# A change to a kernel

A Trainium2 kernel in Tile. Each change is traced through the code before it is run; then its result is given, and at the end why.

## The inputs

From the reference program:

~~~python
D_MODEL = 1024
BATCH = 1
SEQ = 1024
DEPTH = 1
HEAD_DIM = 64
W_FOX = (D_MODEL * 3 // 8) // HEAD_DIM * HEAD_DIM
N_HEADS_FOX = W_FOX // HEAD_DIM
CONV_CH = D_MODEL // 4
W_DIL = D_MODEL - W_FOX - CONV_CH
N_HEADS_DIL = W_DIL // HEAD_DIM
DILATION_PAIRS = ((128, 1), (512, 4), (2048, 16))
CONV_K = 31
FFN_CONV_K = 3
D_FF = ((8 * D_MODEL // 3 + 127) // 128) * 128
Q_BLOCK = 128
EPS = 1e-6
OFF_QA = 0
OFF_KA = OFF_QA + W_FOX
OFF_VA = OFF_KA + W_FOX
OFF_FA = OFF_VA + W_FOX
OFF_QB = OFF_FA + N_HEADS_FOX
OFF_KB = OFF_QB + W_DIL
OFF_VB = OFF_KB + W_DIL
OFF_GV = OFF_VB + W_DIL
OFF_GG = OFF_GV + CONV_CH
N_IN = OFF_GG + CONV_CH
kernel_name = 'hybrid_fox_dilated_conformer_convffn'
_first_inputs = setup_inputs
_narrow_inputs = setup_inputs
~~~

The reference program's inputs, by name, type and shape:

~~~text
x: float32 [1, 1024, 1024]
ln1_g: float32 [1, 1024]
w_in: float32 [1, 1024, 2822]
b_forget: float32 [1, 6]
g_out_fox: float32 [1, 384]
g_out_dil: float32 [1, 384]
conv_w: float32 [1, 31, 256]
conv_b: float32 [1, 256]
cnorm_g: float32 [1, 256]
cnorm_b: float32 [1, 256]
w_o: float32 [1, 1024, 1024]
ln2_g: float32 [1, 1024]
w_up: float32 [1, 1024, 5632]
ffn_conv_w: float32 [1, 3, 5632]
ffn_conv_b: float32 [1, 5632]
w_down: float32 [1, 2816, 1024]
g_final: float32 [1024]
~~~

## The kernel

This version passes the check below.

~~~python
from contextlib import ExitStack, nullcontext
import concourse.bass as bass
import concourse.tile as tile
from concourse import mybir
from concourse._compat import with_exitstack
F32 = mybir.dt.float32
F32R = mybir.dt.float32r
BF16 = mybir.dt.bfloat16
AF = mybir.ActivationFunctionType
ALU = mybir.AluOpType
PSUM = bass.MemoryType.PSUM
P = 128
S = 1024
D = 1024
DT = D // P
NT = S // P
HALF = 512
NFOX = 6
NPAIR = 3
DFF = 2816
NFF = DFF // P
EPS = 1e-6
W0, W1, W2, W3 = 1.0, 0.4, 1.4, 2.0
BIG = 1e30
NOUT1 = 8
N2 = 0
FE = (0, 6, 5, 4)
ORD = (1, 6, 7, 5, 4, 2, 3)
PARTS = ((0, 1, 2), (3, 4, 5), (6, 7, 8))
NPR = 9
SPOS, TPOS = 3, 1
LAST = 2 * NPR
NL = NFF - LAST
C_LN1, C_LN2, C_GF, C_GFOX, C_GDIL = 0, 8, 16, 24, 27
C_CB, C_CNG, C_CNB, C_CW = 30, 32, 34, 36
C_FW = C_CW + 62
C_FB = C_FW + 3 * 44
C_BF = C_FB + 44
N_PAR = C_BF + NFOX
@with_exitstack
def hybrid_trunk(ctx: ExitStack, tc: tile.TileContext, xT, par, win, wvf, wo, wup, wdn,
                 tri, ident, dtab, outT):
    nc = tc.nc
    V, A, G, T = nc.vector, nc.scalar, nc.gpsimd, nc.tensor
    cp = ctx.enter_context(tc.tile_pool(name="cp", bufs=1))
    wp = ctx.enter_context(tc.tile_pool(name="wp", bufs=4))
    ap_ = ctx.enter_context(tc.tile_pool(name="ap", bufs=16))
    dram = ctx.enter_context(tc.tile_pool(name="dram", bufs=1, space=bass.MemoryType.DRAM))
    A.preload_act_table_set("natural_log_exp_and_others")
    prm = cp.tile([P, N_PAR], F32, name="prm")
    onf = cp.tile([P, P], F32, name="onf")
    V.memset(onf, 1.0)
    epst = cp.tile([P, 1], F32, name="epst")
    V.memset(epst, EPS)
    def ln_exp_set():
        tc.keep_in_program_order(A.preload_act_table_set("natural_log_exp_and_others"))
    def col(c):
        return prm[:, c:c + 1]
    def act_tile(name, dt=F32R):
        return ap_.tile([P, S], dt, tag="act", name=name, bufs=16)
    def pair_tile(name, shape=None, dt=F32R):
        return ap_.tile(shape or [P, S], dt, tag="pair", name=name, bufs=8)
    def load_w(src, kt, name, hi_eng=None, lo_eng=None):
        with tc.high_priority():
            raw = wp.tile([P, 4, P], F32, tag="raw", name=f"raw_{name}", bufs=2)
            nc.sync.dma_start(raw[:, 0:kt, :], src)
            hi = wp.tile([P, 4, P], F32R, tag="wh", name=f"wh_{name}", bufs=3)
            lo = wp.tile([P, 4, P], F32R, tag="wl", name=f"wl_{name}", bufs=3)
            if hi_eng is G:
                G.tensor_scalar(hi[:, 0:kt], raw[:, 0:kt], 1.0, 0.0, op0=ALU.mult, op1=ALU.add)
            elif hi_eng is V:
                V.tensor_copy(hi[:, 0:kt], raw[:, 0:kt])
            else:
                A.copy(hi[:, 0:kt], raw[:, 0:kt])
            (lo_eng or G).tensor_sub(lo[:, 0:kt], raw[:, 0:kt], hi[:, 0:kt].bitcast(F32))
        return [(hi[:, j, :], lo[:, j, :]) for j in range(kt)]
    def load_chunk(src, kt, name, **kw):
        w = []
        for k0 in range(0, kt, 4):
            n = min(4, kt - k0)
            w += load_w(src[:, k0:k0 + n, :], n, f"{name}_{k0}", **kw)
        return w
    def mm3(ps, w, x, sl, first, last):
        wh, wl = w
        xh, xl = x
        T.matmul(ps, lhsT=wh, rhs=xh[:, sl], start=first, stop=False)
        T.matmul(ps, lhsT=wh, rhs=xl[:, sl], start=False, stop=False)
        T.matmul(ps, lhsT=wl, rhs=xh[:, sl], start=False, stop=last)
    def mm_gen(ps, ws, xs, sl):
        n = len(ws)
        for i in range(n):
            mm3(ps, ws[i], xs[i], sl, i == 0, i == n - 1)
            yield
    def drain(gen):
        for _ in gen:
            pass
    def mm_all(ps, ws, xs, sl):
        drain(mm_gen(ps, ws, xs, sl))
    def colsum(ps, *srcs):
        for n, o in enumerate(srcs):
            T.matmul(ps, lhsT=onf, rhs=o, start=n == 0, stop=n == len(srcs) - 1)
    def rsqrt(out, ps, n_mean, v, t):
        V.tensor_scalar(v, ps, 1.0 / n_mean, EPS, op0=ALU.mult, op1=ALU.add)
        A.activation(t, v, AF.Ln)
        A.activation(out, t, AF.Exp, scale=-0.5)
        V.tensor_mul(t, out, out)
        V.tensor_mul(t, t, v)
        V.tensor_scalar(t, t, -0.5, 1.5, op0=ALU.mult, op1=ALU.add)
        V.tensor_mul(out, out, t)
    HS = [slice(0, HALF), slice(HALF, S)]
    with ExitStack() as cb_:
        bp = cb_.enter_context(tc.tile_pool(name="bp", bufs=1))
        g1c = bp.tile([P, DT], F32, name="g1c")
        A.dma_start(g1c, par[:, C_LN1:C_LN1 + DT])
        A.dma_start(prm, par)
        idf = bp.tile([P, P], F32, name="idf")
        A.dma_start(idf, ident)
        trf = bp.tile([P, P], F32, name="trf")
        A.dma_start(trf, tri)
        idb = bp.tile([P, P], BF16, name="idb")
        mkb = bp.tile([P, P], BF16, name="mkb")
        ps1 = cb_.enter_context(tc.tile_pool(name="ps1", bufs=2, space=PSUM))
        def sp_tile(name, shape=None, dt=F32):
            return bp.tile(shape or [P, S], dt, tag="sp", name=name, bufs=4)
        def y_tile(name):
            return bp.tile([P, S], F32, tag="y", name=name, bufs=4)
        def mm_ps(name, n=HALF):
            return ps1.tile([P, HALF], F32, tag="mm", name=name, bufs=2)
        def s_ps(name):
            return ps1.tile([P, HALF], F32, tag="s", name=name, bufs=3)
        def pt_ps(name):
            return ps1.tile([P, HALF], F32, tag="pt", name=name, bufs=2)
        def half_rsqrt(out, ps, n_mean, name):
            v = bp.tile([P, HALF], F32, tag="ph", name=f"{name}v", bufs=2)
            t = bp.tile([P, HALF], F32, tag="pl", name=f"{name}t", bufs=2)
            rsqrt(out, ps, n_mean, v, t)
        w_first = [load_chunk(win[c], 8, f"w{c}", hi_eng=G if c == 12 else None) if False else None
                   for c in ()]
        order = (12, 14, 13, 15)
        xs = []
        acc = bp.tile([P, S], F32, tag="cbA", name="xacc", bufs=1)
        wq = [[], []]
        gps = [[mm_ps("gv0a"), mm_ps("gv0b")], [s_ps("gg0a"), s_ps("gg0b")]]
        sq = None
        for k in range(DT):
            xr = sp_tile(f"xr{k}")
            xh, xl = act_tile(f"xh{k}"), act_tile(f"xl{k}")
            parts = HS if k == 0 else [slice(0, S)]
            for n, sl in enumerate(parts):
                with tc.high_priority():
                    nc.sync.dma_start(xr[:, sl], xT[k][:, sl])
                if k in (0, 4):
                    for c in range(2) if k else (n,):
                        wq[c] += load_w(win[order[c]][:, k:k + 4, :], 4, f"w{order[c]}_{k}", hi_eng=G if k else V)
            for sl in parts:
                A.activation(xh[:, sl], xr[:, sl], AF.Identity, scale=g1c[:, k:k + 1])
                V.scalar_tensor_tensor(xl[:, sl], xr[:, sl], g1c[:, k:k + 1], xh[:, sl].bitcast(F32),
                                       op0=ALU.mult, op1=ALU.subtract)
            xs.append((xh, xl))
            for c in range(2):
                for i in range(2):
                    mm3(gps[c][i], wq[c][k], xs[k], HS[i], k == 0, k == DT - 1)
            if k == 0:
                A.activation(acc, xr, AF.Square)
            else:
                if k % 2 == 1:
                    sq = bp.tile([P, 2, S], F32, tag="VS", name=f"sq{k}", bufs=3)
                A.activation(sq[:, k % 2], xr, AF.Square)
                V.tensor_add(acc, acc, sq[:, k % 2])
        r1b = cp.tile([P, S], F32, tag="rb", name="r1b", bufs=1)
        for i in range(2):
            ps = pt_ps(f"r1ps{i}")
            colsum(ps, acc[:, HS[i]])
            half_rsqrt(r1b[:, HS[i]], ps, D, f"r1{i}")
        V.tensor_copy(idb, idf)
        V.tensor_scalar(mkb, trf, -BIG, BIG, op0=ALU.mult, op1=ALU.add)
        r1c = bp.tile([P, NT], F32, name="r1c")
        rps = pt_ps("r1cps")
        for t in range(NT):
            T.transpose(rps[:, 32 * t:32 * t + 32], r1b[0:32, P * t:P * t + P], idf[0:32, 0:32])
        V.tensor_copy(r1c, rps[:, 0:32 * NT].rearrange("p (t c) -> p t c", c=32)[:, :, 0])
        us = [y_tile(f"gv{c}") for c in range(2)]
        gsg = [y_tile(f"gg{c}") for c in range(2)]
        for i in range(2):
            A.copy(us[0][:, HS[i]], gps[0][i])
            V.tensor_copy(gsg[0][:, HS[i]], gps[1][i])
        V.tensor_mul(us[0], us[0], r1b)
        V.tensor_mul(gsg[0], gsg[0], r1b)
        yc = [bp.tile([P, S], F32, tag=f"yc{c}", name=f"yc{c}") for c in range(2)]
        def gates1():
            for dst, wi in ((us[1], 13), (gsg[1], 15)):
                w = load_chunk(win[wi], 8, f"w{wi}")
                for i in range(2):
                    ps = mm_ps(f"g{wi}_{i}")
                    mm_all(ps, w, xs, HS[i])
                    V.tensor_mul(dst[:, HS[i]], ps, r1b[:, HS[i]])
        def gate_mul(c):
            A.activation(gsg[c], gsg[c], AF.Sigmoid)
            ln_exp_set()
            V.tensor_mul(us[c], us[c], gsg[c])
        wv = []
        for g in range(4):
            raw = sp_tile(f"wvr{g}", [P, 2, 390])
            nc.sync.dma_start(raw, wvf[g])
            hi = pair_tile(f"wvh{g}", [P, 2, 390])
            lo = pair_tile(f"wvl{g}", [P, 2, 390])
            A.copy(hi, raw)
            (G if g % 2 else V).tensor_sub(lo, raw, hi.bitcast(F32))
            wv += [(hi[:, j, :], lo[:, j, :]) for j in range(2)]
        fg = bp.tile([P, NT, NFOX], F32, name="fg")
        VS = [bp.tile([P, NT, 4, 64], F32R, tag="VS", name=f"VS{p}", bufs=3) for p in range(NPAIR)]
        for t in range(NT):
            ps = mm_ps(f"vps{t}")
            sl = slice(P * t, P * t + P)
            for k in range(DT):
                (wh, wl), (xh, xl) = wv[k], xs[k]
                T.matmul(ps[:, 0:390], lhsT=xh[:, sl], rhs=wh, start=k == 0, stop=False)
                T.matmul(ps[:, 0:390], lhsT=xh[:, sl], rhs=wl, start=False, stop=False)
                T.matmul(ps[:, 0:390], lhsT=xl[:, sl], rhs=wh, start=False, stop=k == DT - 1)
            vf = bp.tile([P, 390], F32, tag="ev", name=f"vf{t}", bufs=2)
            A.activation(vf, ps[:, 0:390], AF.Identity, scale=r1c[:, t:t + 1])
            for p in range(NPAIR):
                src = vf[:, P * p:P * p + P].rearrange("p (h d) -> p h d", d=64)
                A.copy(VS[p][:, t, 0::3, :], src)
                G.tensor_sub(VS[p][:, t, 1:3, :], src, VS[p][:, t, 0::3, :].bitcast(F32))
            G.tensor_add(fg[:, t, :], vf[:, 384:390], prm[:, C_BF:C_BF + NFOX])
        def proj_q(pr, out):
            QA, QB = pair_tile(f"QA{pr}"), pair_tile(f"QB{pr}")
            out["Q"] = (QA, QB)
            w = load_chunk(win[pr if pr < 3 else pr + 3], 8, f"wq{pr}")
            for i in range(2):
                ps = mm_ps(f"qps{pr}_{i}")
                yield from mm_gen(ps, w, xs, HS[i])
                qs = bp.tile([P, HALF], F32, tag="ev", name=f"qs{pr}_{i}", bufs=2)
                V.scalar_tensor_tensor(qs, ps, -0.125, r1b[:, HS[i]], op0=ALU.mult, op1=ALU.mult)
                h = HS[i]
                A.copy(QA[0:64, h], qs[0:64])
                A.copy(QB[64:128, h], qs[64:128])
                G.tensor_sub(QA[64:128, h], qs[0:64], QA[0:64, h].bitcast(F32))
                G.tensor_sub(QB[0:64, h], qs[64:128], QB[64:128, h].bitcast(F32))
        def proj_k(pr, out):
            KA = pair_tile(f"KA{pr}")
            if pr in (2, 4):
                kk = bp.tile([P, 2, S], F32R, tag="VS", name=f"KBL{pr}", bufs=3)
                KB, KL = kk[:, 0, :], kk[:, 1, :]
            else:
                KB, KL = pair_tile(f"KB{pr}"), pair_tile(f"KL{pr}")
            out["K"], out["KL"] = (KA, KB), KL
            w = load_chunk(win[pr + 3 if pr < 3 else pr + 6], 8, f"wk{pr}")
            for i in range(2):
                ps = mm_ps(f"kps{pr}_{i}")
                for n, _ in enumerate(mm_gen(ps, w, xs, HS[i])):
                    yield
                    if i == 0 and n == 3:
                        out.pop("late", lambda: None)()
                ks = bp.tile([P, HALF], F32, tag="ev", name=f"ks{pr}_{i}", bufs=2)
                V.tensor_mul(ks, ps, r1b[:, HS[i]])
                h = HS[i]
                A.copy(KA[0:64, h], ks[0:64])
                A.copy(KB[64:128, h], ks[64:128])
                G.tensor_scalar(KA[64:128, h], ks[0:64], 1.0, 0.0, op0=ALU.mult, op1=ALU.add)
                G.tensor_scalar(KB[0:64, h], ks[64:128], 1.0, 0.0, op0=ALU.mult, op1=ALU.add)
                V.tensor_sub(KL[0:64, h], ks[0:64], KA[0:64, h].bitcast(F32))
                V.tensor_sub(KL[64:128, h], ks[64:128], KB[64:128, h].bitcast(F32))
        def proj_v(pr, out):
            VSp = bp.tile([P, NT, 4, 64], F32R, tag="VS", name=f"VS{pr}", bufs=3)
            out["V"] = VSp
            w = load_chunk(win[13 + pr], 8, f"wv{pr}")
            vss = []
            def turn_v(i, vs):
                tp = pt_ps(f"vtp{pr}_{i}")
                for j in range(4):
                    T.transpose(tp[:, P * j:P * j + P], vs[:, P * j:P * j + P], idf)
                src = tp.rearrange("p (t h d) -> p t h d", t=4, d=64)
                hi = VSp[:, 4 * i:4 * i + 4, 0::3, :]
                A.copy(hi, src)
                V.tensor_sub(VSp[:, 4 * i:4 * i + 4, 1:3, :], src, hi.bitcast(F32))
            for i in range(2):
                ps = mm_ps(f"vtps{pr}_{i}")
                yield from mm_gen(ps, w, xs, HS[i])
                vs = bp.tile([P, HALF], F32, tag="ev", name=f"vs{pr}_{i}", bufs=2)
                V.tensor_mul(vs, ps, r1b[:, HS[i]])
                if i == 1:
                    turn_v(0, vss[0])
                vss.append(vs)
            out["late"] = lambda: turn_v(1, vss[1])
        def proj(pr, out):
            yield from proj_q(pr, out)
            if pr >= 3:
                yield from proj_v(pr, out)
            else:
                out["V"] = VS[pr]
            yield from proj_k(pr, out)
        def attention(pr, a, bias, fox, y):
            Q, K, KL, VSp = a["Q"], a["K"], a["KL"], a["V"]
            steps = [(i, h) for i in range(NT // 2) for h in range(2)]
            ws = {}
            def scores(n):
                i, h = steps[n]
                ro = slice(64 * h, 64 * h + 64)
                nm = f"{pr}_{i}_{h}"
                ws[n] = []
                for j in range(2):
                    qi = 2 * i + j
                    nk = P * (qi + 1)
                    qsl = slice(P * qi, nk)
                    w = sp_tile(f"w{nm}_{j}")
                    mn = None
                    for c0 in range(0, nk, HALF):
                        m = min(HALF, nk - c0)
                        ks = slice(c0, c0 + m)
                        ps = s_ps(f"s{nm}_{j}_{c0}")
                        diag = fox and c0 + m == nk
                        T.matmul(ps[:, 0:m], lhsT=Q[h][:, qsl], rhs=K[h][:, ks], start=True, stop=False)
                        T.matmul(ps[:, 0:m], lhsT=Q[h][ro, qsl], rhs=KL[ro, ks], start=False, stop=not diag)
                        if diag:
                            T.matmul(ps[:, m - P:m], lhsT=mkb, rhs=idb, start=False, stop=True)
                        m2 = bp.tile([P, 1], F32, tag="mn", name=f"mn{nm}_{j}_{c0}", bufs=8)
                        b = bias[h][:, ks] if fox else bias[h][:, S - nk + c0:S - nk + c0 + m]
                        V.tensor_tensor_reduce(out=w[:, ks], in0=ps[:, 0:m], in1=b, scale=1.0,
                                               scalar=3.0e38 if mn is None else mn,
                                               op0=ALU.add, op1=ALU.min, accum_out=m2)
                        mn = m2
                    den = bp.tile([P, 1], F32, tag="den", name=f"den{nm}_{j}", bufs=4)
                    A.activation(w[:, 0:nk], w[:, 0:nk], AF.Exp, scale=-1.0, bias=mn, accum_out=den)
                    rd = bp.tile([P, 1], F32, tag="rd", name=f"rd{nm}_{j}", bufs=4)
                    V.reciprocal(rd, den)
                    G.tensor_scalar(w[:, 0:nk], w[:, 0:nk], rd, 1.0, op0=ALU.mult, op1=ALU.mult)
                    ws[n].append(w)
                    yield W0 if n < 2 else W1
            def turn(n, m):
                i, h = steps[n]
                nm = f"{pr}_{i}_{h}_{m}"
                blocks = [(2 * m, 0), (2 * m, 1), (2 * m + 1, 0), (2 * m + 1, 1)]
                if m == i:
                    blocks.pop(2)
                pt = pt_ps(f"pt{nm}")
                for b, (kt, j) in enumerate(blocks):
                    T.transpose(pt[:, P * b:P * b + P], ws[n][j][:, P * kt:P * kt + P], idf)
                w = P * len(blocks)
                ph = bp.tile([P, HALF], F32R, tag="ph", name=f"ph{nm}", bufs=2)
                pl = bp.tile([P, HALF], F32R, tag="pl", name=f"pl{nm}", bufs=2)
                A.copy(ph[:, 0:w], pt[:, 0:w])
                V.tensor_sub(pl[:, 0:w], pt[:, 0:w], ph[:, 0:w].bitcast(F32))
                return ph, pl
            def values(n, m, av, phl):
                i, h = steps[n]
                for kk in range(2):
                    kt = 2 * m + kk
                    vt = VSp[:, kt, 2 * h:2 * h + 2, :].rearrange("p f d -> p (f d)")
                    full = m < i or kk == 0
                    o = av[:, 0:256] if full else av[:, P:256]
                    r = slice(256 * kk, 256 * kk + 256 if full else 384)
                    T.matmul(o, lhsT=vt, rhs=phl[0][:, r], start=kt == 0, stop=False)
                    T.matmul(o, lhsT=vt, rhs=phl[1][:, r], start=False, stop=kt == 2 * i + 1)
            yield from scores(0)
            yield from scores(1)
            for n, (i, h) in enumerate(steps):
                ro = slice(64 * h, 64 * h + 64)
                rx = slice(64 - 64 * h, 128 - 64 * h)
                av = ps1.tile([P, 256], F32, tag="av", name=f"av{pr}_{i}_{h}", bufs=1)
                prev = None
                for m in range(i + 1):
                    cur = turn(n, m)
                    yield W2 if n + 2 < len(steps) else W3
                    if prev is not None:
                        values(n, m - 1, av, prev)
                    prev = cur
                if n + 2 < len(steps):
                    yield from scores(n + 2)
                values(n, i, av, prev)
                tmp = bp.tile([P, 256], F32, tag="yt", name=f"yt{pr}_{i}_{h}", bufs=1)
                A.copy(tmp[ro], av[rx])
                V.tensor_add(y[ro, 256 * i:256 * i + 256], av[ro], tmp[ro])
        def mix(main, fill, units):
            due = 0.0
            for weight in main:
                due += weight * units / (4 * W0 + 12 * W1 + 12 * W2 + 8 * W3)
                while due >= 1:
                    due -= 1
                    next(fill, None)
        at = {pr: {} for pr in range(6)}
        def small(name):
            return bp.tile([P, NT * NFOX], F32, name=name)
        fgv = fg.rearrange("p t h -> p (t h)")
        ab, z, t2, pl_ = small("lf_a"), small("lf_z"), small("lf_t"), small("lf_p")
        V.tensor_scalar(ab, fgv, -1.0, None, op0=ALU.mult)
        V.tensor_tensor(ab, ab, fgv, op=ALU.min)
        A.activation(z, ab, AF.Exp)
        V.tensor_scalar(t2, z, 2.0, None, op0=ALU.add)
        V.reciprocal(t2, t2)
        V.tensor_mul(z, z, t2)
        V.tensor_mul(t2, z, z)
        V.tensor_scalar(pl_, t2, 1.0 / 17, None, op0=ALU.mult)
        for n in (15, 13, 11, 9, 7, 5, 3):
            V.scalar_tensor_tensor(pl_, pl_, 1.0 / n, t2, op0=ALU.add, op1=ALU.mult)
        V.scalar_tensor_tensor(pl_, pl_, 1.0, z, op0=ALU.add, op1=ALU.mult)
        V.tensor_scalar(ab, fgv, 0.0, None, op0=ALU.min)
        V.scalar_tensor_tensor(ab, pl_, -2.0, ab, op0=ALU.mult, op1=ALU.add)
        def decay_sums():
            nn = NT * NFOX
            cps = pt_ps("cps")
            T.matmul(cps[:, 0:nn], lhsT=trf, rhs=ab, start=True, stop=False)
            for t in range(NT - 1):
                n = NT - 1 - t
                T.matmul(cps[:, NFOX * (t + 1):nn].rearrange("p (t h) -> p t h", h=NFOX), lhsT=onf,
                         rhs=ab[:, NFOX * t:NFOX * t + NFOX].rearrange("p (o h) -> p o h", o=1)
                         .broadcast_to([P, n, NFOX]), start=False, stop=t == NT - 2)
            csum = small("lf_c")
            V.tensor_copy(csum, cps[:, 0:nn])
            ctp = pt_ps("ctp")
            T.transpose(ctp[0:nn, 0:P], csum, idf)
            ct = bp.tile([nn, P], F32, name="ct")
            V.tensor_copy(ct, ctp[0:nn, 0:P])
            cd = dram.tile([NT, NFOX, P], F32, name="cd")
            nc.sync.dma_start(cd.rearrange("t h s -> (t h) s"), ct)
            return cd
        def decay(h):
            t = cp.tile([P, S], F32, tag="rb2", name=f"cb{h}", bufs=1) if h % 2 else \
                bp.tile([P, S], F32, tag="cbA", name=f"cb{h}", bufs=1)
            src = st["cd"][:, h, :].rearrange("(o t) s -> o t s", o=1)
            nc.sync.dma_start(t.rearrange("p (t s) -> p t s", s=P), src.broadcast_to([P, NT, P]))
            return t
        def conv_taps(c):
            wc, u, y = C_CW + 31 * c, us[c], yc[c]
            V.tensor_scalar(y, u, col(wc + 30), col(C_CB + c), op0=ALU.mult, op1=ALU.add)
            for d in range(1, 31):
                V.scalar_tensor_tensor(y[:, d:], u[:, 0:S - d], col(wc + 30 - d), y[:, d:],
                                       op0=ALU.mult, op1=ALU.add)
        def conv_norm(i):
            if True:
                ps = pt_ps(f"cmu{i}")
                colsum(ps, yc[0][:, HS[i]], yc[1][:, HS[i]])
                for c in range(2):
                    V.scalar_tensor_tensor(yc[c][:, HS[i]], ps, -1.0 / 256, yc[c][:, HS[i]],
                                           op0=ALU.mult, op1=ALU.add)
                q = [bp.tile([P, HALF], F32, tag="ph" if c else "pl", name=f"cq{i}{c}", bufs=2)
                     for c in range(2)]
                for c in range(2):
                    A.activation(q[c], yc[c][:, HS[i]], AF.Square)
                ps = pt_ps(f"cvar{i}")
                colsum(ps, *q)
                rb = bp.tile([P, HALF], F32, tag="ev", name=f"crb{i}", bufs=2)
                half_rsqrt(rb, ps, 256, f"cr{i}")
                for c in range(2):
                    G.tensor_mul(yc[c][:, HS[i]], yc[c][:, HS[i]], rb)
            for c in range(2) if i else ():
                A.activation(yc[c], yc[c], AF.Silu, scale=col(C_CNG + c), bias=col(C_CNB + c))
            if i:
                ln_exp_set()
        def group_norm(ys, i, name, eng):
            q = [bp.tile([P, HALF], F32, tag=("pl", "ph")[c % 2], name=f"{name}q{i}{c}", bufs=2)
                 for c in range(3)]
            for c in range(3):
                A.activation(q[c], ys[c][:, HS[i]], AF.Square)
            for c in range(1, 3):
                eng.tensor_add(q[0], q[0], q[c])
            ps = pt_ps(f"{name}ps{i}")
            colsum(ps, q[0])
            rb = bp.tile([P, HALF], F32, tag="ev", name=f"{name}r{i}", bufs=2)
            half_rsqrt(rb, ps, 384, f"{name}{i}")
            for c in range(3):
                eng.tensor_mul(ys[c][:, HS[i]], ys[c][:, HS[i]], rb)
        dil_tab = None
        yf, yd = [], []
        yhl = [None] * DT
        def split(dst, src, g=None, parts=(slice(0, S),)):
            if yhl[dst] is None:
                yhl[dst] = act_tile(f"yh{dst}"), act_tile(f"yl{dst}")
            h, l = yhl[dst]
            for sl in parts:
                if g is None:
                    A.copy(h[:, sl], src[:, sl])
                    G.tensor_sub(l[:, sl], src[:, sl], h[:, sl].bitcast(F32))
                else:
                    A.activation(h[:, sl], src[:, sl], AF.Identity, scale=col(g))
                    V.scalar_tensor_tensor(l[:, sl], src[:, sl], col(g), h[:, sl].bitcast(F32),
                                           op0=ALU.mult, op1=ALU.subtract)
        x1 = []
        def x1_tile(e):
            x1.append(pair_tile(f"x1_{e}", dt=F32))
            nc.sync.dma_start(x1[e], xT[e])
        CF = (6, 7, 0, 1, 2)
        def out1(e):
            x1_tile(e)
            w = load_chunk(wo[e][:, 6:8], 2, f"woc_{e}") + load_chunk(wo[e][:, 0:3], 3, f"wof_{e}")
            for i in range(2):
                ps = mm_ps(f"oc_{e}_{i}")
                yield from mm_gen(ps, w, [yhl[k] for k in CF], HS[i])
                V.tensor_add(x1[e][:, HS[i]], ps, x1[e][:, HS[i]])
        gate_mul(0)
        gates1()
        gate_mul(1)
        st = {}
        def fill1():
            yield from proj_q(2, at[2])
            conv_norm(0)
            at[2]["V"] = VS[2]
            yield from proj_k(2, at[2])
            conv_norm(1)
        def fill3():
            yield from proj_q(4, at[4])
            group_norm(yf, 0, "rf", G)
            yield from proj_v(4, at[4])
            group_norm(yf, 1, "rf", G)
            yield from proj_k(4, at[4])
        def last_fill():
            for e in range(3):
                yield from out1(e)
        drain(proj_q(0, at[0]))
        st["cd"] = decay_sums()
        at[0]["V"] = VS[0]
        drain(proj_k(0, at[0]))
        for pr in range(6):
            fox = pr < 3
            y = cp.tile([P, S], F32, tag="rb2", name="y4", bufs=1) if pr == 4 else y_tile(f"y{pr}")
            (yf if fox else yd).append(y)
            if fox:
                bias = [decay(2 * pr), decay(2 * pr + 1)]
            elif pr == 3:
                dil_tab = bp.tile([P, S], F32, tag="cbA", name="dil_tab", bufs=1)
                nc.sync.dma_start(dil_tab, dtab)
                bias = [dil_tab, dil_tab]
            if pr == 1:
                fill = fill1()
            elif pr == 3:
                fill = fill3()
            elif pr < 5:
                fill = proj(pr + 1, at[pr + 1])
            else:
                fill = last_fill()
            mix(attention(pr, at[pr], bias, fox, y), fill, (32, 32, 48, 48, 48, 30)[pr])
            drain(fill)
            if pr == 0:
                for c in range(2):
                    conv_taps(c)
            if pr == 4:
                for c in range(2):
                    split(6 + c, yc[c])
                for c in range(3):
                    split(c, yf[c], C_GFOX + c)
        for i in range(2):
            group_norm(yd, i, "rd", V)
            for c in range(3):
                split(3 + c, yd[c], C_GDIL + c, [HS[i]])
        for e in range(3, NOUT1):
            drain(out1(e))
        for e in range(NOUT1, DT):
            x1_tile(e)
    fp = ctx.enter_context(tc.tile_pool(name="fp", bufs=1, reuse_waits="tile"))
    ps2 = ctx.enter_context(tc.tile_pool(name="ps2", bufs=8, space=PSUM, reuse_waits="tile"))
    def bank(name):
        return ps2.tile([P, HALF], F32, tag="up", name=name, bufs=8)
    def cb_tile(name, shape=None, dt=F32):
        return fp.tile(shape or [P, 2, HALF], dt, tag="cb", name=name, bufs=12)
    def hid_tile(tag, name, shape=None, dt=F32R):
        return fp.tile(shape or [P, S], dt, tag="x", name=name, bufs=4)
    def ur_tile(name, shape=None):
        return fp.tile(shape or [P, S], F32, tag="ur", name=name, bufs=2)
    ring = []
    START = "RwwwwRw"
    def raw_tile(name, shape=None):
        ring.append(START[len(ring)] if len(ring) < len(START) else ring[-7])
        if ring[-1] == "R":
            return wp.tile(shape or [P, 4, P], F32, tag="raw", name=name, bufs=2)
        return fp.tile(shape or [P, 4, P], F32, tag="rw2", name=name, bufs=5)
    def load_res(src, kt, name):
        with tc.high_priority():
            raw = fp.tile([P, 4, P], F32, tag="rw2", name=f"raw_{name}", bufs=5)[:, 0:kt]
            nc.sync.dma_start(raw, src)
            t = cb_tile(f"res_{name}", [P, 2, 4, P], F32R)
            hi, lo = t[:, 0, 0:kt], t[:, 1, 0:kt]
            A.copy(hi, raw)
            G.tensor_sub(lo, raw, hi.bitcast(F32))
        return [(hi[:, j, :], lo[:, j, :]) for j in range(kt)]
    tb = [hid_tile("x", f"tb{k}", [P, 2, HALF], F32) for k in range(4)]
    acc2 = ur_tile("acc2")
    sq2 = ur_tile("sq2", [P, 2, HALF])
    r2b = cp.tile([P, S], F32, tag="rb", name="r2b", bufs=1)
    r2vt = cp.tile([P, 2, HALF], F32, tag="rb2", name="r2vt", bufs=1)
    comb = {}
    def half_pair(name, pool, dt=F32):
        if pool == "a":
            return ap_.tile([P, 2, HALF], dt, tag="act", name=name, bufs=16)
        return cb_tile(name, None, dt)
    def comb_tile(b, k, pool):
        comb[b, k] = half_pair(f"{b}_{k}", pool, F32R)
    def comb_split(b, k, src, eng):
        t = comb[b, k]
        A.copy(t[:, 0, :], src)
        eng.tensor_sub(t[:, 1, :], src, t[:, 0, :].bitcast(F32))
    def wsum(j, src=None, n=4):
        if src is None:
            src = {11: wup[j][:, 0:4], 12: wup[j][:, 4:8],
                   21: wup[NFF + j][:, 0:4], 22: wup[NFF + j][:, 4:8]}
        def tile_(name):
            return raw_tile(f"{name}_{j}")[:, 0:n]
        def block(b):
            t = tile_(f"a{b}")
            nc.sync.dma_start(t, src[b])
            return t
        with tc.high_priority() if j not in (0, 1) else nullcontext():
            a11, a21, a22 = block(11), block(21), block(22)
            s1 = tile_("s1")
            V.tensor_add(s1, a21, a22)
            s2 = tile_("s2")
            V.tensor_sub(s2, s1, a11)
            V.tensor_sub(a21, a11, a21)
            a12 = block(12)
            s4 = tile_("s4")
            V.tensor_sub(s4, a12, s2)
        return {1: a11, 2: a12, 3: s4, 4: a22, 5: s1, 6: s2, 7: a21}
    wod = {}
    def out2(e, i):
        ps = bank(f"o2_{e}_{i}")
        if i == 0 and e < 2:
            w = load_chunk(wo[e][:, 3:6], 3, f"od{e}")
        else:
            if e not in wod:
                wod[e] = load_res(wo[e][:, 3:6], 3, f"od{e}")
            w = wod[e]
        mm_all(ps, w, yhl[3:6], HS[i])
        x_ = x1[e][:, HS[i]]
        V.tensor_add(x_, ps, x_)
        q = sq2[:, e % 2, :] if e else acc2[:, HS[i]]
        A.activation(q, x_, AF.Square)
        if 0 < e < DT - 1:
            (V if e > 4 else G).tensor_add(acc2[:, HS[i]], acc2[:, HS[i]], q)
    def norm2(i):
        ps = bank(f"r2ps{i}")
        colsum(ps, acc2[:, HS[i]], sq2[:, 1, :])
        with tc.high_priority():
            rsqrt(r2b[:, HS[i]], ps, D, r2vt[:, 0, :], r2vt[:, 1, :])
    for e in range(DT):
        out2(e, 0)
    ws0 = wsum(0)
    r1w = load_res(wup[1][:, 0:4], 4, "u1a"), load_res(wup[1][:, 4:8], 4, "u1b")
    for b in ("b11", "b21"):
        for k in range(4):
            comb_tile(b, k, "a")
    g1 = [half_pair(f"g1_{k}", "aacc"[k]) for k in range(4)]
    for e in range(DT):
        out2(e, 1)
        if e == N2:
            norm2(0)
        A.activation(g1[e % 4][:, e // 4, :], x1[e][:, HS[1]], AF.Identity, scale=col(C_LN2 + e))
    for r, b in enumerate(("b11", "b21")):
        for k in range(4):
            V.scalar_tensor_tensor(tb[k][:, r, :], x1[4 * r + k][:, HS[0]], col(C_LN2 + 4 * r + k),
                                   r2b[:, HS[0]], op0=ALU.mult, op1=ALU.mult)
            comb_split(b, k, tb[k][:, r, :], G if k % 2 else V)
    PROD = {1: "b11", 2: "b21", 3: "b22", 4: "t4", 5: "t1", 6: "t2", 7: "t3"}
    FULL = slice(0, HALF)
    wcount = [0]
    def wsplit(j, n, t, nk=4):
        with tc.high_priority():
            wcount[0] += 1
            pool, tag, b = (fp, "x", 1) if wcount[0] % 4 == 0 else (wp, "", 3)
            hi = pool.tile([P, 4, P], F32R, tag=f"{tag}wh", name=f"wh{j}_{n}", bufs=b)[:, 0:nk]
            lo = pool.tile([P, 4, P], F32R, tag=f"{tag}wl", name=f"wl{j}_{n}", bufs=b)[:, 0:nk]
            A.copy(hi, t)
            G.tensor_sub(lo, t, hi.bitcast(F32))
        return [(hi[:, k, :], lo[:, k, :]) for k in range(nk)]
    def prod(ps, n, w, late=False, x=None):
        x = x or [comb[PROD[n], k] for k in range(4)]
        x = [(t[:, 0, :], t[:, 1, :]) for t in x]
        if late:
            for k in range(4):
                T.matmul(ps, lhsT=w[k][0], rhs=x[k][0], start=k == 0, stop=False)
                T.matmul(ps, lhsT=w[k][1], rhs=x[k][0], start=False, stop=False)
            for k in range(4):
                T.matmul(ps, lhsT=w[k][0], rhs=x[k][1], start=False, stop=k == 3)
            return
        for k in range(len(w)):
            mm3(ps, w[k], x[k], FULL, k == 0, k == len(w) - 1)
    def early(j, ws, w, then=lambda: None):
        X, X2 = bank(f"x{j}"), bank(f"xx{j}")
        prod(X, 1, w[0])
        then()
        prod(X2, 2, w[1])
        return dict(m={1: X, 2: X2}, ws=ws)
    pre = {0: early(0, ws0, [wsplit(0, n, ws0[n]) for n in (1, 2)], lambda: norm2(1)),
           1: early(1, None, r1w)}
    b11, b21 = [[tb[k][:, r, :] for k in range(4)] for r in range(2)]
    b12, b22 = [[g1[k][:, r, :] for k in range(4)] for r in range(2)]
    g2 = [half_pair(f"g2_{k}", "a") for k in range(4)]
    t3, t2 = [[g2[k][:, r, :] for k in range(4)] for r in range(2)]
    r2h = r2b[:, HS[1]]
    COMB = (("t3", "aacc"), ("t2", "cccc"), ("b22", "cccc"), ("t1", "aaaa"), ("t4", "aacc"))
    for b, pools in COMB:
        for k in range(4):
            comb_tile(b, k, pools[k])
    for k in range(4):
        (G if k % 2 else V).tensor_sub(t3[k], b22[k], b12[k])
    for k in range(4):
        V.tensor_mul(t3[k], t3[k], r2h)
        G.tensor_mul(b22[k], b22[k], r2h)
    for k in range(4):
        V.tensor_add(t2[k], t3[k], b11[k])
        comb_split("t3", k, t3[k], V)
    t1, t4 = b12, b21
    for k in range(4):
        V.tensor_sub(t1[k], b22[k], t2[k])
        G.tensor_sub(t4[k], t2[k], b21[k])
        comb_split("b22", k, b22[k], G)
        comb_split("t2", k, t2[k], V)
    for k in range(4):
        comb_split("t1", k, t1[k], V)
    for k in range(4):
        comb_split("t4", k, t4[k], V if k % 2 else G)
    free = {"a": 0, "c": 0}
    place = {("b11", k): "a" for k in range(4)} | {("b21", k): "a" for k in range(4)}
    for b, pools in COMB:
        place |= {(b, k): pools[k] for k in range(4)}
    def slot_tile(name, shape, dt=F32):
        pool = max(free, key=lambda p: free[p])
        assert free[pool] > 0
        free[pool] -= 1
        if pool == "a":
            return ap_.tile(shape, dt, tag="act", name=name, bufs=16), pool
        return cb_tile(name, shape, dt), pool
    def x_tile(name):
        return fp.tile([P, 2, HALF], F32, tag="x", name=name, bufs=4)
    td = [dram.tile([P, 7, HALF], F32, tag=f"td{p}", name=f"td{p}") for p in range(NPR)]
    hd = [dram.tile([P, S], F32, tag=f"hd{p}", name=f"hd{p}") for p in range(NL)]
    def up(j, pre=None, order=ORD, then=lambda n: None):
        ws = pre["ws"] if pre else wsum(j)
        urg, urv = ur_tile(f"urg{j}"), ur_tile(f"urv{j}")
        sc = cp.tile([P, 2, HALF], F32, tag="rb2", name=f"sc{j}", bufs=1)
        u1, u2 = sc[:, 0, :], sc[:, 1, :]
        h0, h1, g0, g1 = urv[:, HS[0]], urv[:, HS[1]], urg[:, HS[0]], urg[:, HS[1]]
        M = dict(pre["m"]) if pre else {}
        rules = [
            (1, (), lambda: A.copy(u1, M[1])),
            (5, (), lambda: A.copy(h1, M[5])),
            (2, (0,), lambda: V.tensor_add(g0, M[2], u1)),
            (6, (0,), lambda: V.tensor_add(u2, M[6], u1)),
            (7, (3,), lambda: V.tensor_add(h0, M[7], u2)),
            (5, (1, 4), lambda: V.tensor_add(u2, u2, h1)),
            (5, (5,), lambda: V.tensor_add(h1, h1, h0)),
            (4, (6,), lambda: V.tensor_sub(h0, h0, M[4])),
            (3, (5,), lambda: V.tensor_add(g1, M[3], u2)),
        ]
        done = set()
        def evict():
            for n, (m, need, f) in enumerate(rules):
                if n not in done and m in M and done.issuperset(need):
                    f()
                    done.add(n)
        for n in (7, 6, 3, 5, 4) if pre else order:
            w = wsplit(j, n, ws[n])
            M[n] = bank(f"m{n}_{j}")
            prod(M[n], n, w, late=j == 0)
            evict()
            then(n)
            for q in (soon, later):
                if q:
                    q.pop(0)()
        assert len(done) == len(rules)
        gate(j, urg, urv)
    cvs, soon, later = {}, [], []
    def gate(j, urg, urv):
        cg = cp.tile([P, S], F32, tag="rb", name=f"cg{j}", bufs=1)
        cvs[j] = x_tile(f"cv{j}")
        cv = cvs[j].rearrange("p i s -> p (i s)")
        for ur, cc, ch in ((urg, cg, j), (urv, cv, NFF + j)):
            wc = C_FW + 3 * ch
            A.activation(cc, ur, AF.Identity, scale=col(wc + 2), bias=col(C_FB + ch))
            for d in (1, 2):
                V.scalar_tensor_tensor(cc[:, d:], ur[:, 0:S - d], col(wc + 2 - d), cc[:, d:],
                                       op0=ALU.mult, op1=ALU.add)
        def product():
            A.activation(cg, cg, AF.Silu)
            V.tensor_mul(cv, cv, cg)
            if j >= LAST:
                nc.sync.dma_start(hd[j - LAST], cv)
            elif j % 2:
                combine()
        def combine():
            p, b1, b2 = j // 2, cvs.pop(j - 1), cvs.pop(j)
            b11, b12, b21, b22 = b1[:, 0], b1[:, 1], b2[:, 0], b2[:, 1]
            ta, tb = x_tile(f"ta{p}"), x_tile(f"tb{p}")
            t2, t3, t1, t4 = ta[:, 0], ta[:, 1], tb[:, 0], tb[:, 1]
            later.extend([lambda: None] * TPOS + [
                lambda: V.tensor_sub(t3, b22, b12),
                lambda: nc.sync.dma_start(td[p][:, 0, :], b11),
                lambda: (V.tensor_sub(t1, b12, b11), nc.sync.dma_start(td[p][:, 5:7, :], b2)),
                lambda: V.tensor_add(t2, t3, b11),
                lambda: V.tensor_sub(t4, t2, b21),
                lambda: nc.sync.dma_start(td[p][:, 1:3, :], ta),
                lambda: nc.sync.dma_start(td[p][:, 3:5, :], tb),
            ])
        if SPOS is None:
            product()
        else:
            soon.extend([lambda: None] * SPOS + [product])
    hc = {}
    jobs = [(g, n, p) for g in range(len(PARTS)) for n in ORD for p in PARTS[g]]
    loaded = {}
    def feed():
        while jobs and sum(free.values()):
            g, n, p = jobs.pop(0)
            i = ORD.index(n)
            c = (i + 1) // 2
            if (p, c) not in loaded:
                t = loaded[p, c] = x_tile(f"tr{p}_{c}")
                if c:
                    nc.sync.dma_start(t, td[p][:, 2 * c - 1:2 * c + 1, :])
                else:
                    nc.sync.dma_start(t[:, 0], td[p][:, 0, :])
            src = loaded[p, c][:, (i + 1) % 2 if c else 0]
            t, pool = slot_tile(f"hc{p}_{n}", [P, 2, HALF], F32R)
            hc[p, n] = t, pool
            A.copy(t[:, 0, :], src)
            (V if (i + p) % 2 else G).tensor_sub(t[:, 1, :], src, t[:, 0, :].bitcast(F32))
    def release(n):
        for k in range(4):
            free[place[PROD[n], k]] += 1
        feed()
    up(0, pre[0])
    pre[1]["ws"] = wsum(1)
    up(1, pre[1])
    for j in range(2, NFF - 1):
        up(j)
    up(NFF - 1, then=release)
    while soon:
        soon.pop(0)()
    ln_exp_set()
    us_ = [ur_tile(f"u2_{m}", [P, 2, HALF]) for m in range(2)]
    for g, prs in enumerate(PARTS):
        nk = len(prs)
        k0 = 2 * prs[0]
        for m in range(4):
            ka, kb = slice(k0, k0 + nk), slice(k0 + nk, k0 + 2 * nk)
            ws = wsum(f"d{g}_{m}", {11: wdn[m][:, ka], 12: wdn[m][:, kb],
                                    21: wdn[m + 4][:, ka], 22: wdn[m + 4][:, kb]}, nk)
            u2 = us_[m // 2][:, m % 2, :]
            c11, c12, c21, c22 = [x1[m + 4 * r][:, HS[i]] for r in range(2) for i in range(2)]
            for n in ORD:
                w = wsplit(f"d{g}_{m}", n, ws[n], nk)
                ps = bank(f"d{n}_{g}_{m}")
                prod(ps, n, w, x=[hc[p, n][0] for p in prs])
                with tc.high_priority():
                    if n == 1 and g == 0:
                        A.copy(u2, ps)
                    for c in {1: (c11, u2), 2: (c11,), 3: (c12,), 4: (), 5: (c12, c22), 6: (u2,), 7: (c21, c22)}[n]:
                        if (n, g) != (1, 0) or c is not u2:
                            V.tensor_add(c, ps, c)
                    if n == 4:
                        V.tensor_sub(c21, c21, ps)
                if m == 3:
                    for p in prs:
                        free[hc[p, n][1]] += 1
                    feed()
            if g == len(PARTS) - 1:
                for c in (c12, c21, c22):
                    G.tensor_add(c, c, u2)
    def late_tile(name, shape, dt=F32):
        return ap_.tile(shape, dt, tag="act", name=name, bufs=16)
    hlast = []
    for j in range(NL):
        raw = x_tile(f"hr{j}").rearrange("p i s -> p (i s)")
        nc.sync.dma_start(raw, hd[j])
        hh, hl = (slot_tile(f"h{n}{j}", [P, S], F32R)[0] for n in "hl")
        hlast.append((hh, hl))
        for h in HS:
            A.copy(hh[:, h], raw[:, h])
            (G if j % 2 else V).tensor_sub(hl[:, h], raw[:, h], hh[:, h].bitcast(F32))
    wl_ = []
    for e in range(DT):
        wt = slot_tile(f"wl{e}", [P, 2, 4, P], F32R)[0]
        raw = raw_tile(f"rl{e}")[:, 0:NL]
        nc.sync.dma_start(raw, wdn[e][:, LAST:NFF, :])
        A.copy(wt[:, 0, 0:NL], raw)
        (G if e % 2 else V).tensor_sub(wt[:, 1, 0:NL], raw, wt[:, 0, 0:NL].bitcast(F32))
        wl_.append([(wt[:, 0, k, :], wt[:, 1, k, :]) for k in range(NL)])
    QW, QN = 256, S // 256
    def finish(q, fa, sq):
        qsl = slice(QW * q, QW * q + QW)
        ps = bank(f"fps{q}")
        colsum(ps[:, 0:QW], fa[:, 0, :], sq)
        rf_ = fa[:, 1, :]
        rsqrt(rf_, ps[:, 0:QW], D, fa[:, 2, :], fa[:, 3, :])
        for g in range(2):
            o = slot_tile(f"fo{q}_{g}", [P, 4, QW])[0]
            for e4 in range(4):
                x_ = x1[4 * g + e4][:, qsl]
                if e4 < 3 - (g and q == QN - 1):
                    V.scalar_tensor_tensor(o[:, e4, :], x_, col(C_GF + 4 * g + e4), rf_,
                                           op0=ALU.mult, op1=ALU.mult)
                else:
                    G.tensor_mul(o[:, e4, :], x_, rf_)
            nc.sync.dma_start(outT[4 * g:4 * g + 4, :, qsl].rearrange("e p s -> p e s"), o)
    todo = None
    assert sum(free.values()) == 12
    free.update(a=12, c=8)
    for q in range(QN):
        qsl = slice(QW * q, QW * q + QW)
        fa = slot_tile(f"fa{q}", [P, 4, QW])[0]
        fs = slot_tile(f"fs{q}", [P, 4, QW])[0]
        facc = fa[:, 0, :]
        dl = []
        for e in range(DT):
            dl.append(bank(f"dl{q}_{e}"))
            if q == 0:
                for k in range(NL - 1):
                    mm3(dl[e][:, 0:QW], wl_[e][k], hlast[k], qsl, k == 0, False)
        for e in range(DT):
            ps = dl[e][:, 0:QW]
            for k in range(NL - 1 if q == 0 else 0, NL):
                mm3(ps, wl_[e][k], hlast[k], qsl, k == 0, k == NL - 1)
            x_ = x1[e][:, qsl]
            with tc.high_priority() if q == QN - 1 else nullcontext():
                V.tensor_add(x_, ps, x_)
                sq = facc
                if e > 0:
                    sq = fs[:, e % 4, :]
                A.activation(sq, x_, AF.Square)
                if 0 < e < DT - 1:
                    (V if q == QN - 1 and e > 5 else G).tensor_add(facc, facc, sq)
            if e % 4 == 3 or (q, e) == (QN - 1, DT - 2):
                A.activation(x_, x_, AF.Identity, scale=col(C_GF + e))
            if e == FE[q] and todo is not None:
                finish(*todo)
        todo = (q, fa, sq)
    finish(*todo)
def kernel(x, ln1_g, w_in, b_forget, g_out_fox, g_out_dil, conv_w, conv_b, cnorm_g, cnorm_b,
           w_o, ln2_g, w_up, ffn_conv_w, ffn_conv_b, w_down, g_final):
    import numpy as np
    import concourse.bacc as bacc
    from concourse.bass_utils import run_bass_kernel_spmd
    def arr(a):
        return np.asarray(a, dtype=np.float32)
    def cols(v):
        return arr(v).reshape(-1, P).T
    def chunks(w):
        k, n = w.shape
        return np.ascontiguousarray(w.reshape(k // P, P, n // P, P).transpose(2, 1, 0, 3))
    wi = arr(w_in)[0]
    blocks = [wi[:, 0:384], wi[:, 384:768], wi[:, 1158:1542], wi[:, 1542:1926],
              wi[:, 2310:2566], wi[:, 2566:2822], wi[:, 1926:2310]]
    win = chunks(np.concatenate(blocks, axis=1))
    wvf = np.ascontiguousarray(wi[:, 768:1158].reshape(4, 2, P, 390).transpose(0, 2, 1, 3))
    wo = chunks(arr(w_o)[0])
    wup = chunks(arr(w_up)[0])
    wdn = chunks(arr(w_down)[0])
    order = [2 * p + r for g in PARTS for r in range(2) for p in g] + list(range(LAST, NFF))
    wdn = np.ascontiguousarray(wdn[:, :, order, :])
    par = np.concatenate([
        cols(ln1_g), cols(ln2_g), cols(g_final), cols(g_out_fox), cols(g_out_dil),
        cols(conv_b), cols(cnorm_g), cols(cnorm_b),
        arr(conv_w)[0].T.reshape(2, P, 31).transpose(1, 0, 2).reshape(P, 62),
        arr(ffn_conv_w)[0].T.reshape(44, P, 3).transpose(1, 0, 2).reshape(P, 132),
        cols(ffn_conv_b),
        np.broadcast_to(arr(b_forget)[0], (P, NFOX)),
    ], axis=1)
    xT = np.ascontiguousarray(arr(x)[0].T.reshape(DT, P, S))
    idx = np.arange(P)
    tri = (idx[:, None] <= idx[None, :]).astype(np.float32)
    delta = (S - P) + idx[:, None] - np.arange(S)[None, :]
    mult = ((delta >= 0) & (delta <= 128)).astype(np.int64) \
        + ((delta >= 0) & (delta <= 512) & (delta % 4 == 0)) \
        + ((delta >= 0) & (delta <= 2048) & (delta % 16 == 0))
    dtab = np.where(mult > 0, -np.log(np.maximum(mult, 1)), BIG).astype(np.float32)
    ins = dict(xT=xT, par=np.ascontiguousarray(par), win=win, wvf=wvf, wo=wo, wup=wup, wdn=wdn,
               tri=tri, ident=np.eye(P, dtype=np.float32), dtab=dtab)
    nc = bacc.Bacc("TRN2", target_bir_lowering=False, num_devices=1)
    aps = {k: nc.dram_tensor(f"in_{k}", v.shape, F32, kind="ExternalInput").ap() for k, v in ins.items()}
    aps["outT"] = nc.dram_tensor("outT", (DT, P, S), F32, kind="ExternalOutput").ap()
    with tile.TileContext(nc) as tc:
        hybrid_trunk(tc, **aps)
    r = run_bass_kernel_spmd(nc, [{f"in_{k}": v for k, v in ins.items()}], core_ids=[0])
    return np.ascontiguousarray(r.results[0]["outT"].reshape(D, S).T).reshape(1, S, D)
~~~

## The check

Each version is built for the chip and then run in the instruction-level simulator with its race detector on. The run must end, and the outputs must be finite and agree with the reference within bounds. A version can fail by a data race, a semaphore race, a deadlock, NaN or inf, wrong values, a read of memory that it has not written, or a refusal by the build. The simulator fills memory that was never written with NaN and refuses most reads of bytes that still belong to an earlier tile. Tile gives a tile its slot at its first write; tiles of one tag take their slots in the order in which the code first writes them, while other ready work may be reordered; a deadlock over slots is found when the kernel is built.

## Change 1, to the kernel above

~~~diff
--- before.py
+++ after.py
@@ -28,7 +28,7 @@
 ORD = (1, 6, 7, 5, 4, 2, 3)
 PARTS = ((0, 1, 2), (3, 4, 5), (6, 7, 8))
 NPR = 9
-SPOS, TPOS = 3, 1
+SPOS, TPOS = 3, 3
 LAST = 2 * NPR
 NL = NFF - LAST
 C_LN1, C_LN2, C_GF, C_GFOX, C_GDIL = 0, 8, 16, 24, 27
~~~

### Trace

1. The diff has one hunk: `SPOS, TPOS = 3, 1` becomes `3, 3`. `SPOS` is unchanged. `TPOS` is used only in `combine()`, as the number of no-ops put on `later` ahead of seven real actions. It therefore moves V subtractions/additions and sync DMAs that touch `ta`, `tb` (pool `fp`, tag `x`, 4 slots), the `cv` tiles (same tag) and DRAM `td[p]`. No shape, bank or index changes.

2. Pop rate. Each product in `up` runs `for q in (soon, later): if q: q.pop(0)()`, so one entry comes off each list, `soon` first. `up(0)` and `up(1)` get `pre` and run five products; from `up(2)` on there are seven, numbered 0 to 6 here. `gate(j)` comes after the loop and appends three no-ops and `product` to `soon`.

3. First trips. `up(0)`: both lists are empty, then `gate(0)` writes `cv0`. `up(1)`: products 0 to 2 pop no-ops, product 3 pops `product` for j=0; j is even, so no `combine`. Then `gate(1)` writes `cv1`. `up(2)`: product 3 pops `product` for j=1, which calls `combine` and extends `later`; the same iteration then pops the first `later` entry. Pops on `later` within `up(2)` are thus at products 3, 4, 5, 6: four of them.

4. Old schedule (`TPOS` 1): product 3 no-op, 4 `t3`, 5 DMA of `b11`, 6 `t1` with the DMA of `b2`. Both `ta0` (through `t3 = ta[:, 1]`) and `tb0` (through `t1 = tb[:, 0]`) get first writes before `gate(2)` writes `cv2`. Order on tag `x`: cv0, cv1, ta0, tb0, cv2. Four slots hold the first four; cv2 waits for cv0, whose last reader is `V.tensor_add(t2, t3, b11)`, an instruction needing no new slot.

5. New schedule (`TPOS` 3): products 3, 4, 5 no-ops, 6 `t3`. Then `gate(2)` runs. `up(3)`: product 0 DMA of `b11`, 1 `t1` plus DMA of `b2`, 2 `t2`, 3 `t4`, 4 DMA of `ta`, 5 DMA of `tb`. The first-write order on tag `x` is now cv0, cv1, ta0, cv2, tb0, cv3.

6. Question: does `tb0` find a slot? The tag has `bufs=4` in `x_tile`, and `tb0` is its fifth tile in this run. The earlier tenants `tb0..tb3` of the norm stage are last read by the splits before `up(0)`, so they free up normally. The four holders at `tb0`'s first write are:
 - cv0: read by `V.tensor_sub(t1, b12, b11)` itself, since `b11, b12 = b1[:, 0], b1[:, 1]`, and later by `t2`.
 - cv1: read by `td[p][:, 5:7, :]`, queued after `t1`, and by `t4`, which writes `tb[:, 1]`.
 - ta0: `t2` is still to be written, and `td[p][:, 1:3, :]` then reads it.
 - cv2: needed by its own product and by the pair-1 combine, in `up(4)` and after.

7. Could any of these be released before `t1`? cv0 is the earliest candidate, but the instruction that would give `tb0` its slot is itself a reader of cv0. cv1 waits for `t4`, which writes into `tb0`. ta0 waits for `t2` and its DMA; could those go ahead of `t1`? `t2` needs only `t3` and cv0, so by data alone it and the `ta` DMA are independent of `t1`. But `t4` reads `t2 = ta[:, 0]` and writes `tb0`, so ta0's release also waits on `tb0`. cv2 waits for cv3: the pair-1 combine reads both, and cv3 is first written after `tb0` on the same tag.

8. Could the scheduler write `tb0` ahead of `cv2`? First writes within a tag follow code order, and `gate(2)` precedes `t1` in the code, so the order of step 5 stands. The cycle is closed: `t1` needs a slot, and every slot's release depends on `t1` or on something behind it.

9. Remaining places. List backlog: ten entries end at product 5 of `up(3)`, before the next `combine` in `up(4)`, so `later` does not pile up. The last pair, j=17, finishes in `up(19)`, before `feed` in `up(21)` reads `td`. Operands of the moved instructions are unchanged. These places are sound but are not reached.

10. Weighing: the slot cycle on tag `x` at pair 0 is certain on every schedule, and it is met while Tile allocates slots, so the forecast is a deadlock found at the build.

Verdict before the run: it deadlocks (chance of passing: 3 in 100).

### Result

The version deadlocked.

~~~text
DeadlockException: Deadlock detected!
Tile tb0_6525 (needed by I-6644, InstTensorTensor from kernel.py::787) is waiting for a slot of tag 'x' of pool 'fp' (bufs=4); all of that tag's slots are held by cv0_6301, cv1_6423, cv2_6582, ta0_6524.
Tile urg4_6767 (needed by I-6883, InstTensorTensor from kernel.py::736) is waiting for a slot of tag 'ur' of pool 'fp' (bufs=2); all of that tag's slots are held by urv3_6605, urv4_6768.
Tile sc5_6928 (needed by I-6946, InstTensorCopy from kernel.py::734) is waiting for a slot of tag 'rb2' of pool 'cp' (bufs=1); all of that tag's slots are held by sc4_6769.
Tile wh6_5_7146 (needed by I-7148, InstTensorCopy from kernel.py::661) is waiting for a slot of tag 'xwh' of pool 'fp' (bufs=1); all of that tag's slots are held by wh5_3_7048.
Tile a12_7_7244 (needed by I-7245, InstDMACopy from kernel.py::600) is waiting for a slot of tag 'raw' of pool 'wp' (bufs=2); all of that tag's slots are held by a11_7_7233, a12_6_7085.
Tile m3_5_7052 (needed by I-7053, InstMatmult from kernel.py::86) is waiting for a slot of tag 'up' of pool 'ps2' (bufs=8); all of that tag's slots are held by m1_5_6933, m2_4_6870, m2_5_7033, m3_4_6888, m4_5_7014, m5_5_6991, m6_5_6952, m7_5_6972.
Tile wh6_4_7170 (needed by I-7172, InstTensorCopy from kernel.py::661) is waiting for a slot of tag 'wh' of pool 'wp' (bufs=3); all of that tag's slots are held by wh6_1_7092, wh6_6_7110, wh6_7_7128.
Tile s1_7_7239 (needed by I-7240, InstTensorTensor from kernel.py::605) is waiting for a slot of tag 'rw2' of pool 'fp' (bufs=5); all of that tag's slots are held by a21_7_7235, a22_6_7078, a22_7_7237, s1_6_7080, s4_6_7087.
If the tiles on a line above must be live at the same time, raise bufs= for their tag or give some of them another tag.
  line 970, in kernel: with tile.TileContext(nc) as tc:
~~~

## Trying a fix

Steps 5 to 8 found it: `tb0_6525` waits on tag `x` (bufs=4) behind `cv0_6301`, `cv1_6423`, `cv2_6582` and `ta0_6524`. The repair must put `t1` before `gate(2)`; pairing it with `t3` at product 6 keeps `TPOS` 3 and needs no fifth slot.

~~~diff
--- before.py
+++ after.py
@@ -783,7 +783,7 @@
             t2, t3, t1, t4 = ta[:, 0], ta[:, 1], tb[:, 0], tb[:, 1]
             later.extend([lambda: None] * TPOS + [
-                lambda: V.tensor_sub(t3, b22, b12),
+                lambda: (V.tensor_sub(t3, b22, b12), V.tensor_sub(t1, b12, b11)),
                 lambda: nc.sync.dma_start(td[p][:, 0, :], b11),
-                lambda: (V.tensor_sub(t1, b12, b11), nc.sync.dma_start(td[p][:, 5:7, :], b2)),
+                lambda: nc.sync.dma_start(td[p][:, 5:7, :], b2),
                 lambda: V.tensor_add(t2, t3, b11),
                 lambda: V.tensor_sub(t4, t2, b21),
~~~

The first writes on tag `x` return to cv0, cv1, ta0, tb0, cv2. cv2 then waits only for cv0, whose remaining readers, the `b11` DMA and `t2`, need no new slot. The list keeps seven actions and empties at product 5 of `up(3)`, before the next `combine`. The new risk is that `t2` now stands at product 2 rather than 0, so ready work must pass the stalled `gate(2)` a little further. That weighs little. Chance of passing: 92 in 100.

The patched version passed the check.

The pass confirms that pairing `t1` with `t3` cures the slot cycle; the patched version was not run on a chip. It gives up the delay of `t1`, which stays at product 6 as before the change, while the other three vector operations and all four DMAs keep theirs. "must put `t1` before `gate(2)`" is too strong: a fifth slot for tag `x`, in `hid_tile` as well as `x_tile`, would also break the cycle if `fp` had room, which no run tested.

## Why change 1 failed

The deciding rule is Tile's, as the check states it: a slot is given at the first write, and tiles of one tag are first written in code order. With `TPOS` 1 both `ta0` and `tb0` were first written in `up(2)`, ahead of `gate(2)`. Only cv2 then waited, for cv0, whose remaining reader in the code, `t2`, needed no new slot.

On a chip. The build stops while the instructions are being ordered, so no program exists and nothing reaches a chip.

The trace in hindsight. Steps 5 to 7 decided it: the first-write order against four slots, and a holder-by-holder check that each release lies behind `t1`. Step 8 holds too: the message shows cv2 already in its slot while `tb0` waits. The patched version leaves the count of step 9 as it was: ten `later` entries, four popped in `up(2)` and six in `up(3)`, and pair 8 ends at product 5 of `up(19)`.

To carry over. When a change delays queued work in a software pipeline, list the first writes of each shared tag in code order across the next stage's allocation. If a tile then comes after its slots are full, check for each holder whether every remaining use of it, not only the last, can run without that tile; one holder that passes can give up its slot.
